# A change to a kernel

A Trainium2 kernel in raw Bass for eight cores. Each change is traced through the code before it is run; then its result is given, and at the end why.

## The inputs

From the reference program:

~~~python
D_MODEL = 1024
BATCH = 1
SEQ = 1024
DEPTH = 1
HEAD_DIM = 64
NSA_HEADS = 8
NSA_KV = 2
SWA_HEADS = 8
SWA_KV = 2
SWA_WINDOW = 128
NSA_CMP_LEN = 32
NSA_CMP_STRIDE = 16
NSA_CMP_HIDDEN = 4 * HEAD_DIM
NSA_SEL_LEN = 64
NSA_TOP_N = 16
NSA_WINDOW = 512
BLOCK_Q = 128
SEL_Q_BLOCK = 64
D_FF = 4 * D_MODEL
LN_EPS = 1e-5
NEG_INF = -1e30
FORCE_SCORE = 1e9
NSA_Q = NSA_HEADS * HEAD_DIM
NSA_KVW = NSA_KV * HEAD_DIM
SWA_Q = SWA_HEADS * HEAD_DIM
SWA_KVW = SWA_KV * HEAD_DIM
IN_SIZES = (NSA_Q, NSA_KVW, NSA_KVW, NSA_KVW, NSA_KVW, NSA_KVW, NSA_KVW, 3 * NSA_HEADS, SWA_Q, SWA_KVW, SWA_KVW, D_MODEL, D_MODEL)
IN_COLS = sum(IN_SIZES)
kernel_name = "nsa_swa_sink_hybrid_deepnorm"
_drawn_inputs = setup_inputs
def setup_inputs(seed: int = 0) -> dict:
    key = jax.random.key(seed)
    ks = jax.random.split(key, 18)
    beta = (8.0 * DEPTH) ** -0.25
    def nrm(k, shape, scale):
        return jax.random.normal(k, shape, jnp.float32) * scale
    return {
        "x": nrm(ks[0], (BATCH, SEQ, D_MODEL), 1.0),
        "w_in": nrm(ks[1], (DEPTH, D_MODEL, IN_COLS), D_MODEL ** -0.5),
        "cmp_pos_k": nrm(ks[2], (DEPTH, NSA_CMP_LEN, HEAD_DIM), 0.02),
        "cmp_w1_k": nrm(ks[3], (DEPTH, NSA_CMP_LEN, HEAD_DIM, NSA_CMP_HIDDEN), (NSA_CMP_LEN * HEAD_DIM) ** -0.5),
        "cmp_w2_k": nrm(ks[4], (DEPTH, NSA_CMP_HIDDEN, HEAD_DIM), NSA_CMP_HIDDEN ** -0.5),
        "cmp_pos_v": nrm(ks[5], (DEPTH, NSA_CMP_LEN, HEAD_DIM), 0.02),
        "cmp_w1_v": nrm(ks[6], (DEPTH, NSA_CMP_LEN, HEAD_DIM, NSA_CMP_HIDDEN), (NSA_CMP_LEN * HEAD_DIM) ** -0.5),
        "cmp_w2_v": nrm(ks[7], (DEPTH, NSA_CMP_HIDDEN, HEAD_DIM), NSA_CMP_HIDDEN ** -0.5),
        "sink_logits": nrm(ks[8], (DEPTH, SWA_HEADS), 0.5),
        "w_branch_a": nrm(ks[9], (DEPTH, NSA_Q, D_MODEL), beta * NSA_Q ** -0.5),
        "w_branch_b": nrm(ks[10], (DEPTH, SWA_Q, D_MODEL), beta * SWA_Q ** -0.5),
        "w_out": nrm(ks[11], (DEPTH, D_MODEL, D_MODEL), beta * D_MODEL ** -0.5),
        "ln1_g": 1.0 + nrm(ks[12], (DEPTH, D_MODEL), 0.02),
        "ln1_b": nrm(ks[13], (DEPTH, D_MODEL), 0.02),
        "w_up": nrm(ks[14], (DEPTH, D_MODEL, D_FF), D_MODEL ** -0.5),
        "w_down": nrm(ks[15], (DEPTH, D_FF, D_MODEL), beta * D_FF ** -0.5),
        "ln2_g": 1.0 + nrm(ks[16], (DEPTH, D_MODEL), 0.02),
        "ln2_b": nrm(ks[17], (DEPTH, D_MODEL), 0.02),
    }
def setup_inputs(seed=0):
    import zlib
    import numpy as np
    out = dict(_drawn_inputs(seed))
    spreads = {}
    factors = {'cmp_pos_k': 8.0,
     'cmp_w1_k': 8.0,
     'cmp_w2_k': 7.933,
     'cmp_pos_v': 8.0,
     'cmp_w1_v': 3.642,
     'sink_logits': 8.0,
     'ln1_g': 2.774,
     'ln2_g': 8.172,
     'ln2_b': 8.219,
     'ln1_b': 6.667}
    for name, (base, spread) in spreads.items():
        noise = np.random.default_rng([zlib.crc32(name.encode()), seed]).standard_normal(out[name].shape)
        drawn = base * np.exp(spread * noise) if base else spread * noise
        out[name] = __import__('jax').numpy.asarray(drawn.astype(out[name].dtype))
    for name, factor in factors.items():
        out[name] = (out[name] * factor).astype(out[name].dtype)
    return out
~~~

## The kernel

This version passes the check below. Parts that the changes do not touch are left out, as marked.

~~~python
from contextlib import ExitStack
import numpy as np
import concourse.bass as bass
from concourse import mybir
F32 = mybir.dt.float32
F32R = mybir.dt.float32r
ALU = mybir.AluOpType
ACT = mybir.ActivationFunctionType
CORES = 8
P = 128
SEQ = 1024
D_MODEL = 1024
HEAD_DIM = 64
HEADS = 8
KV = 2
R = HEADS // KV
CMP_LEN = 32
CMP_STRIDE = 16
CMP_HIDDEN = 4 * HEAD_DIM
# ... lines 20 to 25 left out
BRANCHES = 3
HALF = 512
KT = D_MODEL // P
KB = SEQ // P
OWN = SEQ - P
CB = SEQ // CMP_STRIDE
CT = CMP_LEN * HEAD_DIM // P
# ... lines 33 to 42 left out
X_PARTS = [(0, slice(0, HALF)), (0, slice(HALF, SEQ))] + [(k, slice(0, SEQ)) for k in range(1, KT)]
# ... lines 44 to 60 left out
UNITS = ([(f"kv{i}", 2, 2 * P) for i in range(KT // 2)] + [("kb", KT, P)]
# ... lines 62 to 69 left out
U = {name: n for n, (name, _, _) in enumerate(UNITS)}
INPUT_READ = U["ks"]
LATE = U["branch0"]
LAST = len(UNITS) - 1
# ... lines 74 to 96 stand in the diff
        u = {"kind": kind, "g": g, "number": len(units), "part0": R * len(units), "block0": block, "seg0": seg}
        u["row"] = {"swa": [("swa", SWA0, SWA_KEYS, 0)], "slc": [("slc", 0, SEQ, 0)],
                    "wc": [("win", WIN0, WIN_KEYS, 0), ("cmp", 0, CB, WIN_KEYS)]}[kind]
        u["blocks"] = [(what, k // P, at + k - key0) for what, key0, keys, at in u["row"]
# ... lines 101 to 109 left out
ALL_BLOCKS = [(u, i) for u in ATT for i in range(len(u["blocks"]))]
PT_RING = 4
T_BANKS = (4, 5)
OUT_BANK, GATE_BANK = 6, 7
# ... lines 114 to 121 stand in the diff
PARTS = [(u, r) for u in ATT for r in range(R)]
TURNED_BEFORE = [0, 0, 0, ATT[1]["block0"] + len(ATT[1]["blocks"])] + [u["block0"] + len(u["blocks"]) for u in ATT[2:4]]
def attention_order():
    keys = [sum(n for _, _, n, _ in u["row"]) for u, _ in PARTS]
    work = {"project_kw": [6.4], "project_ks": [5.2] * 2,
            "scores": [0.08 * (len(u["row"]) - 1) + 2 * (n + 64 * (len(u["row"]) - 1)) / 2400 for (u, _), n in zip(PARTS, keys)], "maxima": [0.1 * len(u["row"]) + n / 960 for (u, _), n in zip(PARTS, keys)],
            "exp": [0.28 * len(u["row"]) + n / 1200 for (u, _), n in zip(PARTS, keys)], "sums": [0.07] * len(PARTS),
            "scale": [0.18 * len(u["row"]) + n / 1000 for (u, _), n in zip(PARTS, keys)],
            "turn": [0.43] * BLOCKS, "high": [0.48] * BLOCKS, "low": [0.6] * BLOCKS, "weigh": [0.43] * BLOCKS,
            "out_part": [0.48] * len(STEP_END), "out": [0.7] * len(STEP_END),
            "o_high": [0.27] * len(STEP_END), "o_low": [0.34] * len(STEP_END),
# ... lines 133 to 139 stand in the diff
    engines = {"pe": ("project_kw", "project_ks", "gelu_turn", "compress", "turn", "weigh", "scores", "piece", "branch_b", "branch_a"),
# ... lines 141 to 147 stand in the diff
    def handover(producer, engine):
# ... lines 149 to 160 stand in the diff
        if kind in ("scores", "maxima", "exp", "sums", "scale"):
            u, r = PARTS[n]
            first_slc = u["number"] == KV
            return {"scores": {"maxima": n if n == KV * R else n - 1, "piece": HIDDEN_PIECES, "ks_low": 4 * KV if first_slc else 0,
# ... lines 165 to 167 left out
        if kind in ("turn", "high", "low", "weigh"):
# ... lines 169 to 173 left out
        gate = n - HIDDEN_PIECES
        return {"project_kw": lambda: {"piece": HIDDEN_PIECES, **split(U["kw"], 1)},
# ... lines 176 to 181 left out
                "hidden_out": lambda: {"piece": HIDDEN_PIECES}, "gelu_cube": lambda: {"hidden_out": 1},
                "gelu_tanh": lambda: {"gelu_cube": 1}, "gelu_end": lambda: {"gelu_tanh": 1},
# ... lines 184 to 194 stand in the diff
                "branch_a": lambda: {"branch_b": HEADS, "o_low": KV + 1, **split(U["branch2"], n)}}[kind]()
    ends = {kind: [] for kind in work}
    free = dict.fromkeys(engines, 0.0)
    order = {engine: [] for engine in engines}
    while any(len(ends[kind]) < len(work[kind]) for kind in work):
# ... lines 200 to 207 left out
        _, _, engine, kind, n, start = min(ready)
# ... lines 209 to 213 left out
def layer(nc, x_t, x_own, key_token, query_token, weights, cmp_w2, cmp_pos, sinks, ln, out):
    ctx = ExitStack()
    base = 16512
    def sb(name, at, shape, dt=F32):
        return nc.alloc_sbuf_tensor_at(name, shape, dt, offset=base + int(at * 1024))
    def sem(name):
        return ctx.enter_context(nc.semaphore(name))
# ... lines 221 to 226 left out
    gate = sb("gate", 0.65625, [P, BRANCHES * HEADS])
    pos_t = sb("pos_t", 0.75, [P, 2, CT])
# ... lines 229 to 238 left out
    UNIT = 2 * D_MODEL
    w_raw = [sb(f"w_raw{i}", at, [P, UNIT]) for i, (at, _, _) in enumerate(RAW_RING)]
# ... lines 241 to 243 left out
    xl = sb("xl", 67, [P, KT, SEQ], F32R)
    xh = sb("xh", 99, [P, KT, SEQ], F32R)
# ... lines 246 to 251 left out
    MIXERS = ("swa", "nsa")
# ... lines 253 to 263 left out
    TURNED_TOKENS = P * VALUE_KINDS.count(1)
    V_SLOT = [KV * sum(VALUE_KINDS[:b]) for b in range(KB + 1)]
    v_all = sb("v_all", 169, [P, V_SLOT[KB], 2 * HEAD_DIM], F32R)
# ... lines 267 to 276 stand in the diff
    g_u = sb("g_u", 161, [P, 2 * CMP_HIDDEN])
# ... lines 278 to 285 stand in the diff
    w2 = sb("w2", 206, [P, 2, 3 * HEAD_DIM])
    ln_rows = sb("ln_rows", 107, [P, 4, D_MODEL])
# ... lines 288 to 298 left out
    ps = ctx.enter_context(nc.psum_tensor("ps", [P, 8, HALF], F32))
    def wide(bank):
        return ps[:, bank:bank + 2, :].rearrange("p a b -> p (a b)")
    KC_BANK, VC_BANK, KB_BANK, Q_BANK, HIDDEN_BANK = 0, 2, 4, (5, 6), 7
# ... lines 303 to 306 left out
    VALUES = [((3,), 5), ((4,), 6), ((0, 1, 2), 1), ((5,), 2), ((6,), 0), ((7,), 1)]
# ... lines 308 to 311 left out
    w_loaded = [sem(f"w_loaded{i}") for i in range(len(RAW_RING))]
    w_hi_ready = sem("w_hi_ready")
    w_lo_ready = sem("w_lo_ready")
    unit_done = sem("unit_done")
    x_loaded = [sem(f"x_loaded{part}") for part in range(len(X_PARTS))]
# ... lines 317 to 323 stand in the diff
    edge_ready = sem("edge_ready")
    pos_in = sem("pos_in")
# ... lines 326 to 332 left out
    t_slc_ready = sem("t_slc_ready")
    t_swa_ready = sem("t_swa_ready")
# ... lines 335 to 345 stand in the diff
    q_copied = [sem(f"q_copied_{m}") for m in MIXERS]
    q_turned = sem("q_turned")
# ... lines 348 to 408 left out
    def sum_part(i):
        return ps[:, SUM_BANK[i], 0:SUM_PARTS[i].stop - SUM_PARTS[i].start]
# ... lines 411 to 416 stand in the diff
        return unit(w_lo, RAW_SLOT, n)
    def probs(u):
# ... lines 419 to 427 left out
    def value_block(u, i):
        what, b, _ = u["blocks"][i]
# ... lines 430 to 441 left out
    def halves_of(n):
        tiles = UNITS[n][1]
        return slice(0, tiles // 2), slice(tiles // 2, tiles)
    def value_slots(group):
        blocks, bank = VALUES[group]
# ... lines 447 to 452 left out
    def _(sp):
        def load_unit(n):
            if RAW_BEFORE[n] is not None:
                sp.wait_ge(unit_done, RAW_BEFORE[n] + 1)
            elif n >= LATE:
                sp.wait_ge(row_max, SEGS)
                if RAW_RING[RAW_SLOT[n]][0] != QUERIES_AT:
# ... lines 460 to 479 stand in the diff
            sp.dma_start(out[:, cols], final[:, cols]).then_inc(stored, 16)
        sp.wait_ge(stored, 16 * len(SUM_PARTS))
    @block.gpsimd
    def _(pool):
        pool.dma_start(pos_t[:, :, :], cmp_pos).then_inc(pos_in, 16)
# ... lines 485 to 490 left out
                           fill=1.0, base=0, channel_multiplier=1).then_inc(ident_ready, 1)
        pool.memset(eps[:, :], LN_EPS).then_inc(eps_ready, 1)
# ... lines 493 to 515 stand in the diff
        pool.wait_ge(key_in, 16)
        pool.tensor_scalar(t_slc[:, :], t_slc[:, :], query[:, :], -1.0, ALU.subtract, ALU.mult).then_inc(distance_step, 1)
        pool.wait_ge(distance_step, 1)
        pool.affine_select(out=t_slc[:, :], in_=t_slc[:, :], pattern=[[-1, SEQ]], compare_op=ALU.is_ge,
                           fill=MASKED, base=OWN, channel_multiplier=1).then_inc(t_slc_ready, 1)
# ... lines 521 to 524 left out
        pool.affine_select(out=t_cmp[:, :], in_=t_cmp[:, :], pattern=[[-CMP_STRIDE, CB]], compare_op=ALU.is_ge,
                           fill=MASKED, base=OWN - (CMP_LEN - 1), channel_multiplier=1).then_inc(t_cmp_ready, 1)
        pool.wait_ge(unit_done, U["cmp_w1_3"] + 1)
# ... lines 528 to 534 left out
        def scale(u, r):
# ... lines 536 to 543 left out
        for _, n in ORDER["pool"]:
            scale(*PARTS[n])
    @block.scalar
    def _(act):
        def split(n):
            for half in range(2):
                split_half(n, half)
        def split_half(n, half):
            act.wait_ge(w_loaded[RAW_SLOT[n]], 16 * (RAW_USE[n] + 1))
            done_before = HI_RING[HI_SLOT[n]][3]
            if HI_BEFORE[n] is not None:
                act.wait_ge(unit_done, HI_BEFORE[n] + 1)
            elif done_before:
                act.wait_ge(unit_done, done_before)
            tiles = halves_of(n)[half]
            act.activation(hi_of(n)[:, tiles], unit(w_raw, RAW_SLOT, n)[:, tiles], ACT.Copy).then_inc(w_hi_ready, 1)
        def keys_high(what, bank, copies=range(2 * KV), half=0):
            for copy in copies:
                g, to = divmod(copy, 2)
                rows = slice(g * HEAD_DIM, (g + 1) * HEAD_DIM)
                act.activation(keys_in(k_hi, what, slice(to * HEAD_DIM, (to + 1) * HEAD_DIM), g, half),
                               keys_out(what, bank, rows), ACT.Copy).then_inc(k_hi_ready[what], 1)
        def queries_high(m):
            act.wait_ge(q_turned, MIXERS.index(m) + 1)
            for head in range(HEADS):
                rows = slice((head % 2) * HEAD_DIM, (head % 2 + 1) * HEAD_DIM)
                act.activation(q_st[m][rows, head, :], ps[rows, QT_BANK[m], (head // 2) * P:(head // 2 + 1) * P],
                               ACT.Copy, scale=query_scale(m, head)).then_inc(q_hi_ready, 1)
        def values_high(group):
            if group < len(VALUES) - 1:
                act.wait_ge(v_done, group + 1)
            else:
# ... lines 576 to 614 stand in the diff
            values_high(group)
        def hidden_out():
            act.wait_ge(unit_done, U["cmp_w1_3"] + 1)
            act.activation(g_in[:, :], ps[:, HIDDEN_BANK, :], ACT.Copy).then_inc(hidden_copied, 1)
        def gelu_tanh():
            act.wait_ge(gelu_step, 3)
            act.activation(g_u[:, :], g_t[:, :], ACT.Tanh, scale=float(GELU_IN)).then_inc(tanh_done, 1)
        def gelu_turned():
            act.wait_ge(g_turn_done, 1)
            act.activation(g_turned[:, :, :, :], ps[:, GT_BANK, :].rearrange("p (a b c) -> p a b c", a=2, b=2),
                           ACT.Copy).then_inc(g_turned_ready, 1)
        def compressed_high():
            act.wait_ge(cmp_done, 1)
            act.activation(k_hi["cmp"][:, :, :], ps[:, CMP_BANK, 0:KV * CB].rearrange("p (g c) -> p g c", g=KV),
                           ACT.Copy).then_inc(cmp_hi_ready, 1)
            act.activation(v_cmp[:, :, 0:HEAD_DIM], cmp_values, ACT.Copy).then_inc(cmp_hi_ready, 1)
# ... lines 631 to 639 left out
        def turned_high(t, u, i):
            rows = CB if u["blocks"][i][0] == "cmp" else P
# ... lines 642 to 653 left out
        def output_high(step):
            u = CLOSING[STEP_END[step]]
            tiles = slice(2 * u["g"], 2 * u["g"] + 2)
            act.wait_ge(o_ready, 2 * (step + 1))
            act.activation(o_hi[u["mixer"]][:, tiles, :], o_raw[u["mixer"]][:, tiles, :], ACT.Copy).then_inc(o_hi_ready, 1)
        def gate_out(c):
# ... lines 660 to 663 left out
        for kind, n in ORDER["act"]:
# ... lines 665 to 681 left out
            elif kind == "kw_high":
                act.wait_ge(unit_done, U["kw"] + 1)
# ... lines 684 to 696 left out
                gelu_turned()
            elif kind == "cmp_high":
# ... lines 699 to 706 stand in the diff
            act.wait_ge(merged_turned, half + 1)
            act.activation(turned_hi[:, half * HT:(half + 1) * HT, :],
                           ps[:, MT_BANK + half, :].rearrange("p (t q) -> p t q", t=HT), ACT.Copy).then_inc(mt_hi_ready, 1)
# ... lines 710 to 716 left out
        for q in range(len(QUARTERS)):
            act.wait_ge(h_turned, q + 1)
            act.activation(turned_hi[:, q * QT:(q + 1) * QT, :],
                           ps[:, HT_BANK[q], 0:QUARTER].rearrange("p (t q) -> p t q", t=QT), ACT.Copy).then_inc(ht_hi_ready, 1)
# ... lines 721 to 754 left out
    def _(dve):
        def split(n):
            for half in range(2):
                split_half(n, half)
        def split_half(n, half):
            dve.wait_ge(w_hi_ready, 2 * n + half + 1)
            tiles = halves_of(n)[half]
            dve.tensor_tensor(lo_of(n)[:, tiles], unit(w_raw, RAW_SLOT, n)[:, tiles], hi_of(n)[:, tiles],
                              ALU.subtract).then_inc(w_lo_ready, 1)
        def keys_low(what, bank, copies=range(2 * KV), half=0):
            dve.wait_ge(k_hi_ready[what], 2 * KV * (half + 1))
            for copy in copies:
                g, to = divmod(copy, 2)
                rows = slice(g * HEAD_DIM, (g + 1) * HEAD_DIM)
                dve.tensor_tensor(keys_in(k_lo, what, slice(to * HEAD_DIM, (to + 1) * HEAD_DIM), g, half),
                                  keys_out(what, bank, rows), keys_in(k_hi, what, rows, g, half),
                                  ALU.subtract).then_inc(k_lo_ready[what], 1)
        def queries_low(m):
            dve.wait_ge(q_hi_ready, HEADS * (MIXERS.index(m) + 1))
            for head in range(HEADS):
                rows = slice((head % 2) * HEAD_DIM, (head % 2 + 1) * HEAD_DIM)
                other = slice((1 - head % 2) * HEAD_DIM, (2 - head % 2) * HEAD_DIM)
                dve.scalar_tensor_tensor(out=q_st[m][other, head, :],
                                         in0=ps[rows, QT_BANK[m], (head // 2) * P:(head // 2 + 1) * P],
                                         scalar=query_scale(m, head), in1=q_st[m][rows, head, :],
                                         op0=ALU.mult, op1=ALU.subtract).then_inc(q_lo_ready, 1)
        def values_low(group):
            dve.wait_ge(v_hi_ready, group + 1)
# ... lines 783 to 792 stand in the diff
                split(U["kv0"] + k // 2)
            dve.wait_ge(xh_ready, part + 1)
            dve.tensor_tensor(xl[:, k, cols], x_raw[:, k, cols], xh[:, k, cols], ALU.subtract).then_inc(xl_ready, 1)
        split(U["kb"])
        dve.wait_ge(sinks_in, 16)
# ... lines 798 to 823 stand in the diff
                          ALU.is_ge, ALU.mult).then_inc(absent_blocks, 1)
        dve.wait_ge(seen_ready, 1)
# ... lines 826 to 828 left out
        def gelu_cube():
# ... lines 830 to 832 left out
            dve.tensor_scalar(g_t[:, :], g_t[:, :], 0.044715, 1.0, ALU.mult, ALU.add).then_inc(gelu_step, 1)
            dve.wait_ge(gelu_step, 2)
            dve.tensor_tensor(g_t[:, :], g_t[:, :], g_in[:, :], ALU.mult).then_inc(gelu_step, 1)
        def gelu_end():
            dve.wait_ge(tanh_done, 1)
            dve.tensor_scalar(g_u[:, :], g_u[:, :], 1.0, 0.5, ALU.add, ALU.mult).then_inc(gelu_step, 1)
# ... lines 839 to 848 left out
        def maxima(u, r):
# ... lines 850 to 857 left out
            for s, (what, _, keys, at) in enumerate(u["row"]):
# ... lines 859 to 863 left out
                dve.tensor_tensor_reduce(out=probs(u)[:, r, at:at + keys],
                                         in0=score_row(u["part0"] + r)[:, at + score_skip(u, what):at + score_skip(u, what) + keys],
                                         in1=table[:, :],
                                         scale=slope(u["mixer"], head),
# ... lines 868 to 874 left out
        def turned_low(t, u, i):
            rows = CB if u["blocks"][i][0] == "cmp" else P
# ... lines 877 to 888 left out
        def output_low(step):
            u = CLOSING[STEP_END[step]]
            m, tiles = u["mixer"], slice(2 * u["g"], 2 * u["g"] + 2)
# ... lines 892 to 894 left out
        for kind, n in ORDER["dve"]:
# ... lines 896 to 918 left out
        def branch_done(side, half):
            if half == 0:
                dve.wait_ge(y_half_done, side + 1)
            else:
                dve.wait_ge(unit_done, U["branch0"] + 2 * side + 2)
        dve.wait_ge(sig_ready, 1)
        for half, cols in enumerate(halves):
            branch_done(0, half)
            dve.tensor_tensor(side_b[:, cols], sig[:, cols], ps[:, Y_BANK[0] + half, :], ALU.mult).then_inc(gated, 1)
        def merge(half):
# ... lines 929 to 934 left out
            dve.tensor_tensor(merged[:, cols], merged[:, cols], side_b[:, cols], ALU.add).then_inc(merged_ready, 1)
        def merged_low(half):
            dve.wait_ge(mt_hi_ready, half + 1)
            dve.tensor_tensor(turned_lo[:, half * HT:(half + 1) * HT, :],
# ... lines 939 to 954 stand in the diff
                if i < len(SUM_PARTS) - 1:
                    dve.wait_ge(sum_part_done, (len(SUM_PARTS) - 1) * n + i + 1)
                else:
                    dve.wait_ge(unit_done, done_units)
                dve.scalar_tensor_tensor(out=dst[:, cols], in0=rest[:, cols], scalar=ALPHA, in1=sum_part(i),
                                         op0=ALU.mult, op1=ALU.add).then_inc(z_ready, 1)
# ... lines 961 to 968 left out
        def centre(n, dst, cols):
            dve.scalar_tensor_tensor(out=dst[:, cols], in0=dst[:, cols], scalar=mean_var[:, n, 0:1],
                                     in1=ln_rows[:, 2 * n, cols], op0=ALU.subtract, op1=ALU.mult).then_inc(centred, 1)
# ... lines 972 to 974 left out
        def shift(n, dst, cols, count):
            dve.wait_ge(rstd_ready, n + 1)
            dve.wait_ge(centred, count)
            dve.scalar_tensor_tensor(out=dst[:, cols], in0=dst[:, cols], scalar=rstd[:, n, 1:2],
                                     in1=ln_rows[:, 2 * n + 1, cols], op0=ALU.mult, op1=ALU.add).then_inc(shifted, 1)
        def normed_low(q):
            dve.wait_ge(ht_hi_ready, q + 1)
            dve.tensor_tensor(turned_lo[:, q * QT:(q + 1) * QT, :],
                              ps[:, HT_BANK[q], 0:QUARTER].rearrange("p (t q) -> p t q", t=QT),
                              turned_hi[:, q * QT:(q + 1) * QT, :], ALU.subtract).then_inc(ht_lo_ready, 1)
# ... lines 985 to 993 left out
        normed_low(len(QUARTERS) - 1)
        def hidden_low(j):
# ... lines 996 to 1002 stand in the diff
                split(U[f"up{2 * j + 3}"])
            split(U[f"down{2 * j}"])
# ... lines 1005 to 1019 left out
    def _(pe):
        def product(outs, stat_hi, stat_lo, moving_hi, moving_lo, first, last):
            for n, (stat, moving) in enumerate(((stat_hi, moving_hi), (stat_hi, moving_lo), (stat_lo, moving_hi))):
                for to, columns in zip(outs, range(len(outs))):
                    done = pe.matmul(to, stat, moving[columns], start=first and n == 0, stop=last and n == 2)
            return done
        def weights_ready(n, t):
# ... lines 1027 to 1032 stand in the diff
                tokens = [slice(token0 + i * width, token0 + (i + 1) * width) for i in range(len(outs))]
                done = product(outs, hi_of(n)[:, k, :], lo_of(n)[:, k, :], [xh[:, k, t] for t in tokens],
                               [xl[:, k, t] for t in tokens], k == 0, k == KT - 1)
            return done
        pe.wait_ge(idle_ready, 1)
        for _ in range(8):
            pe.matmul(ps[:, IDLE_BANK, :], idle[:, 0:P], idle[:, :], start=True, stop=True)
        for part, (k, cols) in enumerate(X_PARTS):
            n, t = U["kv0"] + k // 2, k % 2
            edges = [slice(c, c + HALF) for c in range(cols.start, cols.stop, HALF)]
            for kind, bank in enumerate((KC_BANK, VC_BANK)):
                columns = slice(kind * P, (kind + 1) * P)
                outs = [ps[:, bank + c.start // HALF, :] for c in edges]
                for hi_w, hi_x in ((True, True), (False, True), (True, False)):
                    if kind == 0 and hi_x:
                        if hi_w:
                            pe.wait_ge(w_hi_ready, 2 * n + t + 1)
# ... lines 1050 to 1052 left out
                    elif kind == 0:
                        pe.wait_ge(xl_ready, part + 1)
                    for to, c in zip(outs, edges):
                        done = pe.matmul(to, (hi_of if hi_w else lo_of)(n)[:, t, columns], (xh if hi_x else xl)[:, k, c],
                                         start=k == 0 and hi_w and hi_x, stop=k == KT - 1 and not hi_x)
# ... lines 1058 to 1070 stand in the diff
            pe.wait_ge(q_copied[side], 1)
            for j in range(HT):
# ... lines 1073 to 1079 stand in the diff
            done = product([ps[:, VT_BANK, 0:TURNED_TOKENS]], hi_of(n)[:, t, 0:P], lo_of(n)[:, t, 0:P],
                           [xh[:, k, 0:TURNED_TOKENS]], [xl[:, k, 0:TURNED_TOKENS]], k == 0, k == KT - 1)
        done.then_inc(vt_done, 1)
        for group, (blocks, bank) in enumerate(VALUES):
# ... lines 1084 to 1090 stand in the diff
                pe.wait_ge(vt_copied, 1)
                for b in blocks:
# ... lines 1093 to 1099 left out
            for k in range(KT):
# ... lines 1101 to 1103 left out
                if b == KB - 1 and t == KT // 2 - 1:
                    done.then_inc(unit_done, 1)
# ... lines 1106 to 1163 left out
        def turn_probs(t, u, i):
            what, _, at = u["blocks"][i]
            rows = CB if what == "cmp" else P
# ... lines 1167 to 1176 left out
        def weigh_values(t):
            u, i = ALL_BLOCKS[t]
            rows = CB if u["blocks"][i][0] == "cmp" else P
# ... lines 1180 to 1190 left out
        def piece_of_unit(piece):
            n, quarter = PIECE_UNITS[piece // 4], piece % 4
            tiles = UNITS[n][1] // 4
            return n, range(quarter * tiles, (quarter + 1) * tiles)
        def hidden_piece(piece):
            n, tiles = piece_of_unit(piece)
            i = n - U["cmp_w1_0"]
# ... lines 1198 to 1209 stand in the diff
            c, k = divmod(piece - HIDDEN_PIECES, KT)
# ... lines 1211 to 1222 stand in the diff
            side = MIXERS.index(m)
            n, t = U["branch0"] + 2 * side + k // 2, k % 2
# ... lines 1225 to 1231 left out
            if half == 1 and t == 1:
                done.then_inc(unit_done, 1)
            elif half == 0 and k == HEADS // 2 - 1:
                done.then_inc(y_half_done, 1)
        for kind, n in ORDER["pe"]:
# ... lines 1237 to 1270 left out
        for half in range(2):
# ... lines 1272 to 1310 left out
        for _ in range(10):
# ... lines 1312 to 1361 left out
def weight_units(w_in, cmp_w1_k, cmp_w1_v, w_branch_a, w_branch_b, w_out, w_up, w_down):
    def tiles(w, row0, count, col0, cols):
# ... lines 1364 to 1373 left out
    for name, count, cols in UNITS:
# ... lines 1375 to 1377 left out
        kind = name.rstrip("0123456789")
# ... lines 1379 to 1385 left out
        elif kind in ("out", "down"):
# ... lines 1387 to 1391 left out
def kernel(x, w_in, cmp_pos_k, cmp_w1_k, cmp_w2_k, cmp_pos_v, cmp_w1_v, cmp_w2_v, sink_logits,
# ... lines 1393 to 1404 left out
    for core in range(CORES):
        own = slice(core * P, (core + 1) * P)
        places = np.arange(SEQ) + P * (core + 1) - SEQ
# ... lines 1408 to 1422 left out
~~~

## The check

Each version is built for the chip and then run in the instruction-level simulator with its race detector on. The run must end, and the outputs must be finite and agree with the reference within bounds. A version can fail by a data race, a semaphore race, a deadlock, NaN or inf, wrong values, a read of memory that it has not written, or a refusal by the build. The simulator fills memory that was never written with NaN and refuses most reads of bytes that still belong to an earlier tile. The race detector takes semaphore waits and drains, with what follows from them, as order. Queue order serves between TensorE's matmuls and transposes, except in the row-tile case below; on another engine it does not order a compute instruction's write after an earlier compute instruction's read, whatever the distance. It also counts as data races, when nothing orders them, two engines on one PSUM bank and 32-partition quadrant, reads included; two matmuls from different row tiles of one tiling mode into one bank and quadrant; and two Pool instructions in which different Q7 cores both read or both write the same 16 partitions, the cores being counted from each operand's start partition. A wait on an engine's compute instruction covers its earlier compute instructions. Most reads of SBUF or PSUM bytes last written under another tensor's name are refused, padding included.

## Change 1, to the kernel above

~~~diff
--- before.py
+++ after.py
@@ -74,23 +74,25 @@
 QUERIES_AT = 194
 RAW_RING = ([(3 + 8 * i, 0, LAST) for i in range(5)] + [(67, INPUT_READ + 6, LAST), (QUERIES_AT, LATE + 3, LAST)]
             + [(at, LATE + 7, LAST) for at in (75, 83, 91, 99, 131, 177)])
-HI_RING = ([(43 + 8 * i, 0, LAST, 0) for i in range(3)] + [(169 + 8 * i, 0, U["q3"], 0) for i in range(2)]
+HI_RING = ([(43 + 8 * i, 0, LAST, 0) for i in range(3)] + [(169 + 8 * i, 0, U["kb"], 0) for i in range(2)]
            + [(186, LATE + 2, LAST, LATE)] + [(at, U["out2"], LAST, U["out0"]) for at in (123, 139)])
-def ring(places):
-    slots, before, uses, holder, count = [], [], [], {}, {}
-    for n in range(len(UNITS)):
+WHOLE = [n for n, (name, _, _) in enumerate(UNITS) if name.startswith(("q", "cmp_w1", "gate"))]
+SPLIT = [n for n in range(len(UNITS)) if n not in WHOLE]
+def ring(places, members):
+    slots, before, uses, holder, count = {}, {}, {}, {}, {}
+    for n in members:
         usable = [s for s, place in enumerate(places) if place[1] <= n <= place[2]]
         slot = min(usable, key=lambda s: (holder.get(s, -1), s))
-        slots.append(slot)
-        before.append(holder.get(slot))
-        uses.append(count.get(slot, 0))
+        slots[n] = slot
+        before[n] = holder.get(slot)
+        uses[n] = count.get(slot, 0)
         holder[slot] = n
-        count[slot] = uses[-1] + 1
+        count[slot] = uses[n] + 1
     return slots, before, uses
 def low_parts(n, half):
-    return 2 * n + half + 1
-RAW_SLOT, RAW_BEFORE, RAW_USE = ring(RAW_RING)
-HI_SLOT, HI_BEFORE, _ = ring(HI_RING)
+    return 2 * SPLIT.index(n) + half + 1
+RAW_SLOT, RAW_BEFORE, RAW_USE = ring(RAW_RING, range(len(UNITS)))
+HI_SLOT, HI_BEFORE, _ = ring(HI_RING, SPLIT)
 def attention_units():
     units, seg, block = [], 0, 0
     for kind, g in (("swa", 0), ("swa", 1), ("slc", 0), ("wc", 0), ("slc", 1), ("wc", 1)):
@@ -114,8 +116,8 @@
 PIECE_UNITS = [n for n, (name, _, _) in enumerate(UNITS) if name.startswith(("cmp_w1", "gate"))]
 PIECES = 4 * len(PIECE_UNITS)
 HIDDEN_PIECES = 4 * 4
-SPLIT0 = U["cmp_w1_1"]
-BESIDE = [(n, half) for n in range(SPLIT0, U["out0"]) for half in range(2)]
+BESIDE = [(n, half) for n in SPLIT if U["kw"] <= n < U["out2"] for half in range(2)]
+LOADS = list(range(U["gate0"], U["out2"]))
 CLOSING = {u["block0"] + len(u["blocks"]) - 1: u for u in ATT if u["closes"]}
 FIRST_A = 2
 STEP_END = sorted(CLOSING)
@@ -133,7 +135,7 @@
             "ks_high": [0.48] * 4 * KV, "ks_low": [0.6] * 4 * KV, "kw_high": [1.3], "kw_low": [1.6],
             "hidden_out": [0.48], "gelu_cube": [1.7], "gelu_tanh": [0.5], "gelu_end": [1.1], "gelu_turn": [0.43], "exp_table": [1.4], "sigmoid": [2.3, 0.95],
             "gelu_turned": [0.48], "compress": [0.9], "cmp_high": [0.32], "cmp_low": [0.4],
-            "piece": [0.64] * PIECES, "gate_out": [0.48] * 4,
+            "piece": [0.87] * PIECES, "load": [3.0] * len(LOADS), "gate_out": [0.48] * 4,
             "split_high": [UNITS[n][1] * UNITS[n][2] / 2150 for n, _ in BESIDE],
             "split_low": [UNITS[n][1] * UNITS[n][2] / 1800 for n, _ in BESIDE],
             "branch_b": [0.64] * HEADS, "branch_a": [0.64] * FIRST_A}
@@ -141,7 +143,7 @@
                "act": ("out_part", "o_high", "hidden_out", "gelu_tanh", "gelu_turned", "cmp_high", "ks_high", "kw_high",
                        "high", "exp", "gate_out", "exp_table", "sigmoid", "split_high"),
                "dve": ("out", "o_low", "gelu_cube", "gelu_end", "cmp_low", "kw_low", "low", "sums", "maxima", "ks_low",
-                       "split_low"), "pool": ("scale",)}
+                       "split_low"), "pool": ("scale",), "dma": ("load",)}
     eager = {"split_high": -0.3, "split_low": -0.3, "piece": -0.1, "branch_b": -0.1, "branch_a": -0.1,
              "project_kw": -0.2, "project_ks": -0.2}
     engine_of = {kind: engine for engine, kinds in engines.items() for kind in kinds}
@@ -149,12 +151,16 @@
         return 0.2 if "pe" in (engine_of[producer], engine) else 0.14
     def unit_end(n, slot):
         if n is None:
-            return {"piece": PIECES} if HI_RING[slot][3] else {}
+            return {"piece": PIECES} if slot is not None and HI_RING[slot][3] else {}
         if n < U["cmp_w1_0"]:
             return {}
         if n in (U["kw"], U["ks"]):
             return {"project_kw": 1} if n == U["kw"] else {"project_ks": 2}
+        if n >= U["branch2"]:
+            return {"branch_a": FIRST_A}
         return {"piece": 4 * (PIECE_UNITS.index(n) + 1)} if n in PIECE_UNITS else {"branch_b": HEADS}
+    def loaded(n):
+        return {"load": LOADS.index(n) + 1} if n in LOADS else {}
     def split(n, half):
         return {"split_low": sum(part <= (n, half) for part in BESIDE)}
     def needs(kind, n):
@@ -184,11 +190,12 @@
                 "gelu_turn": lambda: {"gelu_end": 1}, "gelu_turned": lambda: {"gelu_turn": 1},
                 "compress": lambda: {"gelu_turned": 1}, "cmp_high": lambda: {"compress": 1},
                 "cmp_low": lambda: {"cmp_high": 1},
-                "piece": lambda: {"project_ks": 2 * (gate >= 0), **split(PIECE_UNITS[n // 4], n % 4 // 2),
+                "piece": lambda: {"project_ks": 2 * (gate >= 0), **loaded(PIECE_UNITS[n // 4]),
                                   "hidden_out": gate >= 0, "gate_out": max(0, gate) // KT},
                 "exp_table": lambda: {"gelu_tanh": 1}, "sigmoid": lambda: {"exp": len(PARTS), "gate_out": 2 * (n + 1)},
                 "gate_out": lambda: {"piece": HIDDEN_PIECES + KT * (n + 1), "compress": 1},
-                "split_high": lambda: unit_end(HI_BEFORE[BESIDE[n][0]], HI_SLOT[BESIDE[n][0]]),
+                "load": lambda: {**unit_end(RAW_BEFORE[LOADS[n]], None), **({"project_ks": 2} if RAW_BEFORE[LOADS[n]] is None else {})},
+                "split_high": lambda: {**unit_end(HI_BEFORE[BESIDE[n][0]], HI_SLOT[BESIDE[n][0]]), **loaded(BESIDE[n][0])},
                 "split_low": lambda: {"split_high": n + 1},
                 "branch_b": lambda: {"piece": PIECES, "maxima": len(PARTS), "o_low": n % (HEADS // 2) // 2 + 1,
                                      **split(U["branch0"] + n % (HEADS // 2) // 2, n % 2)},
@@ -267,10 +274,7 @@
     k_hi["cmp"] = sb("k_hi_cmp", 184, [P, KV, CB], F32R)
     k_lo["cmp"] = sb("k_lo_cmp", 184.5, [P, KV, CB], F32R)
     v_cmp = sb("v_cmp", 185, [CB, KV, 2 * HEAD_DIM], F32R)
-    kcs = [sb(f"kcs{i}", 147 + 4 * i, [P, SEQ]) for i in range(2 * KV)]
     cx_raw = [sb(f"cx_raw{i}", 131 + 8 * i, [P, CT, KV * CB]) for i in range(2)]
-    cx_lo = [sb(f"cx_lo{i}", 131 + 8 * i, [P, CT, KV * CB], F32R) for i in range(2)]
-    cx_hi = [sb(f"cx_hi{i}", 147 + 8 * i, [P, CT, KV * CB], F32R) for i in range(2)]
     vt_rows = sb("vt_rows", 163, [P, TURNED_TOKENS])
     g_in = sb("g_in", 157, [P, 2 * CMP_HIDDEN])
     g_t = sb("g_t", 159, [P, 2 * CMP_HIDDEN])
@@ -278,8 +282,7 @@
     g_out = sb("g_out", 163, [P, 2 * CMP_HIDDEN])
     g_turned = sb("g_turned", 157, [P, 2, 2, P])
     sig = sb("sig", 157, [P, 2 * D_MODEL])
-    xoh = sb("xoh", 186, [P, KT, P], F32R)
-    xol = sb("xol", 190, [P, KT, P], F32R)
+    xo = sb("xo", 186, [P, KT, P])
     q_st = {m: sb(f"q_st_{m}", QUERIES_AT + 4 * i, [P, HEADS, P], F32R) for i, m in enumerate(MIXERS)}
     q_rows = sb("q_rows", 202, [P, 2, HALF])
     t_slc = sb("t_slc", 202, [P, SEQ])
@@ -317,7 +320,7 @@
     idle_ready = sem("idle_ready")
     xh_ready = sem("xh_ready")
     xl_ready = sem("xl_ready")
-    own_copied = sem("own_copied")
+    xo_in = sem("xo_in")
     ident_step = sem("ident_step")
     ident_ready = sem("ident_ready")
     eps_ready = sem("eps_ready")
@@ -335,11 +338,7 @@
     t_win_ready = sem("t_win_ready")
     absent_blocks = sem("absent_blocks")
     t_cmp_ready = sem("t_cmp_ready")
-    kc_staged = sem("kc_staged")
-    vc_staged = sem("vc_staged")
     cx_ready = sem("cx_ready")
-    cx_hi_ready = sem("cx_hi_ready")
-    cx_lo_ready = sem("cx_lo_ready")
     selected_half_done = sem("selected_half_done")
     k_hi_ready = {what: sem(f"k_hi_ready_{what}") for what in KEYS}
     k_lo_ready = {what: sem(f"k_lo_ready_{what}") for what in KEYS}
@@ -411,6 +410,12 @@
     def unit(buffers, slots, n):
         _, tiles, cols = UNITS[n]
         return buffers[slots[n]][:, 0:tiles * cols].rearrange("p (t c) -> p t c", t=tiles)
+    def raw_of(n):
+        return unit(w_raw, RAW_SLOT, n)
+    def block_tokens(kind, g, parity):
+        rows = wide((KC_BANK, VC_BANK)[kind])[g * HEAD_DIM:(g + 1) * HEAD_DIM, :]
+        return bass.AP(tensor=rows.tensor, offset=rows.offset + parity,
+                       ap=[list(rows.ap[0]), [2, CT], [CMP_STRIDE, CB - 1]])
     def hi_of(n):
         return unit(w_hi, HI_SLOT, n)
     def lo_of(n):
@@ -460,20 +465,21 @@
                     sp.wait_ge(values_done, BLOCKS)
             elif n > INPUT_READ:
                 sp.wait_ge(unit_done, INPUT_READ + 1)
-                sp.wait_ge(own_copied, 2)
             sp.dma_start(unit(w_raw, RAW_SLOT, n), weights[n]).then_inc(w_loaded[RAW_SLOT[n]], 16)
         for part, (k, cols) in enumerate(X_PARTS):
             if part == 0 or (k % 2 == 0 and k > 0):
                 load_unit(U["kv0"] + k // 2)
             sp.dma_start(x_raw[:, k, cols], x_t[k][:, cols]).then_inc(x_loaded[part], 16)
-        for n in range(U["kb"], LATE + 4):
+        load_unit(U["kb"])
+        sp.dma_start(xo[:, :, :], x_t[:, :, OWN:SEQ].rearrange("k p s -> p k s")).then_inc(xo_in, 16)
+        for n in range(U["q0"], U["out2"]):
             load_unit(n)
         sp.wait_ge(row_max, SEGS)
         sp.dma_start(xres[:, :], x_own).then_inc(xres_in, 16)
         sp.wait_ge(probs_turned, ATT[5]["block0"])
         for i in range(4):
             sp.dma_start(ln_rows[:, i, :], ln[i].partition_broadcast(P)).then_inc(ln_in[i // 2], 16)
-        for n in range(LATE + 4, len(UNITS)):
+        for n in range(U["out2"], len(UNITS)):
             load_unit(n)
         for part, cols in enumerate(SUM_PARTS):
             sp.wait_ge(shifted, len(QUARTERS) + part + 1)
@@ -493,23 +499,6 @@
         for kind in range(2):
             blocks = cx_raw[kind][:, :, :].rearrange("p t (g c) -> p t g c", g=KV)
             pool.memset(blocks[:, :, :, CB - 1:CB], 0.0).then_inc(edge_ready, 1)
-        pool.wait_ge(xl_ready, len(X_PARTS))
-        pool.tensor_copy(xoh[:, :, :], xh[:, :, OWN:SEQ]).then_inc(own_copied, 1)
-        pool.tensor_copy(xol[:, :, :], xl[:, :, OWN:SEQ]).then_inc(own_copied, 1)
-        pool.wait_ge(pos_in, 16)
-        for kind in range(2):
-            if kind == 0:
-                pool.wait_ge(kc_staged, 2 * KV)
-            else:
-                pool.wait_ge(vc_staged, 2 * KV)
-            for g in range(KV):
-                seq = kcs[KV * kind + g][:, :].rearrange("p (c t two) -> p two t c", t=CT // 2, two=2)
-                for late in range(2):
-                    tiles = slice(late * CT // 2, (late + 1) * CT // 2)
-                    pool.tensor_tensor(cx_raw[kind][:, tiles, g * CB:(g + 1) * CB - 1],
-                                       seq[:, 0, :, late:late + CB - 1],
-                                       pos_t[:, kind, tiles].unsqueeze(2).to_broadcast([P, CT // 2, CB - 1]),
-                                       ALU.add).then_inc(cx_ready, 1)
         pool.wait_ge(q_turned, 2)
         pool.dma_start(t_slc[:, :], key_token.partition_broadcast(P)).then_inc(key_in, 16)
         pool.wait_ge(query_in, 16)
@@ -576,39 +565,26 @@
                 act.wait_ge(unit_done, U["v1"] + 1)
             slots, found = value_slots(group)
             act.activation(v_all[:, slots, 0:HEAD_DIM], found, ACT.Copy).then_inc(v_hi_ready, 1)
-        def blocks_high(kind):
-            act.wait_ge(edge_ready, kind + 1)
-            act.wait_ge(cx_ready, 4 * KV)
-            act.activation(cx_hi[kind][:, :, :], cx_raw[kind][:, :, :], ACT.Copy).then_inc(cx_hi_ready, 1)
         for part, (k, cols) in enumerate(X_PARTS):
             if part == 0 or (k % 2 == 0 and k > 0):
                 split(U["kv0"] + k // 2)
             act.wait_ge(x_loaded[part], 16)
             act.activation(xh[:, k, cols], x_raw[:, k, cols], ACT.Copy).then_inc(xh_ready, 1)
-        for name in ("kb", "q0", "q1"):
-            split(U[name])
-        act.wait_ge(unit_done, U["kb"])
-        for g in range(KV):
-            rows = slice(g * HEAD_DIM, (g + 1) * HEAD_DIM)
-            act.activation(kcs[g][0:HEAD_DIM, :], wide(KC_BANK)[rows, :], ACT.Copy).then_inc(kc_staged, 1)
-            act.activation(kcs[g][HEAD_DIM:P, 0:SEQ - 1], wide(KC_BANK)[rows, 1:SEQ], ACT.Copy).then_inc(kc_staged, 1)
-        for name in ("q2", "q3"):
-            split(U[name])
+        split(U["kb"])
+        split(U["v0"])
         act.wait_ge(unit_done, U["kb"] + 1)
         keys_high("swa", KB_BANK)
-        split(U["v0"])
+        split(U["v1"])
         act.wait_ge(unit_done, U["q1"] + 1)
         act.activation(q_rows[:, 0, :], ps[:, Q_BANK[0], :], ACT.Copy).then_inc(q_copied[0], 1)
-        for name in ("v1", "cmp_w1_0"):
-            split(U[name])
+        act.wait_ge(unit_done, U["q3"] + 1)
+        act.activation(q_rows[:, 1, :], ps[:, Q_BANK[1], :], ACT.Copy).then_inc(q_copied[1], 1)
         act.wait_ge(vt_done, 1)
         act.activation(vt_rows[:, :], ps[:, VT_BANK, 0:TURNED_TOKENS], ACT.Copy).then_inc(vt_copied, 1)
         queries_high("swa")
         for group in range(len(VALUES)):
             if group == 3:
                 queries_high("nsa")
-            if group in (1, 4):
-                blocks_high(group // 4)
             if group == len(VALUES) - 1:
                 act.wait_ge(unit_done, U["v1"] + 1)
                 act.activation(gate[:, :], ps[:, VALUES[group][1], 3 * KVW:VALUE_COLS], ACT.Sigmoid).then_inc(gate_ready, 1)
@@ -699,8 +675,6 @@
                 compressed_high()
             else:
                 split_half(*BESIDE[n])
-        split(U["out0"])
-        split(U["out1"])
         act.wait_ge(exp_warm, 1)
         act.activation(warm[:, :], eps[:, :], ACT.Sqrt).then_inc(sqrt_warm, 1)
         for half in range(2):
@@ -783,10 +757,15 @@
             slots, found = value_slots(group)
             dve.tensor_tensor(v_all[:, slots, HEAD_DIM:2 * HEAD_DIM], found, v_all[:, slots, 0:HEAD_DIM],
                               ALU.subtract).then_inc(v_lo_ready, 1)
-        def blocks_low(kind):
-            dve.wait_ge(cx_hi_ready, kind + 1)
-            dve.tensor_tensor(cx_lo[kind][:, :, :], cx_raw[kind][:, :, :], cx_hi[kind][:, :, :],
-                              ALU.subtract).then_inc(cx_lo_ready, 1)
+        def blocks(kind):
+            dve.wait_ge(pos_in, 16)
+            dve.wait_ge(edge_ready, kind + 1)
+            for g in range(KV):
+                for parity in range(2):
+                    rows = slice(parity * HEAD_DIM, (parity + 1) * HEAD_DIM)
+                    dve.tensor_tensor(cx_raw[kind][rows, :, g * CB:(g + 1) * CB - 1], block_tokens(kind, g, parity),
+                                      pos_t[rows, kind, :].unsqueeze(2).to_broadcast([HEAD_DIM, CT, CB - 1]),
+                                      ALU.add).then_inc(cx_ready, 1)
         dve.memset(idle[:, :], 0.0).then_inc(idle_ready, 1)
         for part, (k, cols) in enumerate(X_PARTS):
             if part == 0 or (k % 2 == 0 and k > 0):
@@ -798,26 +777,16 @@
         dve.tensor_scalar(sink_neg[:, :], sink_row[:, :], -1.0, None, ALU.mult).then_inc(sink_neg_ready, 1)
         dve.wait_ge(query_in, 16)
         dve.tensor_scalar(seen[:, :], query[:, :], float(CMP_LEN - 1), None, ALU.is_ge).then_inc(seen_ready, 1)
-        for name in ("q0", "q1"):
-            split(U[name])
+        split(U["v0"])
         dve.wait_ge(unit_done, U["kb"])
-        for g in range(KV):
-            rows = slice(g * HEAD_DIM, (g + 1) * HEAD_DIM)
-            dve.tensor_copy(kcs[KV + g][0:HEAD_DIM, :], wide(VC_BANK)[rows, :]).then_inc(vc_staged, 1)
-            dve.tensor_copy(kcs[KV + g][HEAD_DIM:P, 0:SEQ - 1], wide(VC_BANK)[rows, 1:SEQ]).then_inc(vc_staged, 1)
-        for name in ("q2", "q3", "v0"):
-            split(U[name])
+        blocks(0)
+        split(U["v1"])
         keys_low("swa", KB_BANK)
-        split(U["v1"])
-        dve.wait_ge(unit_done, U["q3"] + 1)
-        dve.tensor_copy(q_rows[:, 1, :], ps[:, Q_BANK[1], :]).then_inc(q_copied[1], 1)
-        split(U["cmp_w1_0"])
+        blocks(1)
         queries_low("swa")
         for group in range(len(VALUES)):
             if group == 3:
                 queries_low("nsa")
-            if group in (1, 4):
-                blocks_low(group // 4)
             values_low(group)
         dve.wait_ge(t_slc_ready, 1)
         dve.tensor_scalar(t_cmp[:, :], t_slc[:, :].rearrange("p (c t) -> p c t", t=CMP_STRIDE)[:, :, 0], MASKED / 2, MASKED,
@@ -939,16 +908,12 @@
                               ps[:, MT_BANK + half, :].rearrange("p (t q) -> p t q", t=HT),
                               turned_hi[:, half * HT:(half + 1) * HT, :], ALU.subtract).then_inc(mt_lo_ready, 1)
         merge(0)
-        split_half(U["out0"], 0)
         merged_low(0)
-        split_half(U["out0"], 1)
-        split_half(U["out1"], 0)
+        split_half(U["out2"], 0)
         merge(1)
-        split_half(U["out1"], 1)
-        split_half(U["out2"], 0)
+        split_half(U["out2"], 1)
         merged_low(1)
-        split_half(U["out2"], 1)
-        for name in ("out3", "up0"):
+        for name in ("out3", "up0", "up1"):
             split(U[name])
         def moments(n, rest, done_units, dst):
             for i, cols in enumerate(SUM_PARTS):
@@ -996,7 +961,6 @@
             dve.wait_ge(u_hi_ready, j + 1)
             dve.tensor_tensor(u_lo[j % 2][:, :, :], ps[:, UT_BANK[j % 2], :].rearrange("p (t q) -> p t q", t=HT),
                               u_hi[j % 2][:, :, :], ALU.subtract).then_inc(u_lo_ready, 1)
-        split(U["up1"])
         split(U["up2"])
         for j in range(FC):
             if j + 1 < FC:
@@ -1027,6 +991,8 @@
             half, rest = divmod(t, UNITS[n][1] // 2)
             if rest == 0:
                 pe.wait_ge(w_lo_ready, low_parts(n, half))
+        def whole_ready(n):
+            pe.wait_ge(w_loaded[RAW_SLOT[n]], 16 * (RAW_USE[n] + 1))
         def project_keys(n, outs, token0, width):
             for k in range(KT):
                 weights_ready(n, k)
@@ -1058,13 +1024,13 @@
             if t == 1:
                 done.then_inc(unit_done, 1)
         project_keys(U["kb"], [ps[:, KB_BANK, 0:SWA_KEYS]], SWA0, SWA_KEYS).then_inc(unit_done, 1)
+        pe.wait_ge(xo_in, 16)
         for i in range(4):
             n = U["q0"] + i
+            whole_ready(n)
             for t in range(KT // 2):
-                weights_ready(n, t)
                 k = (i % 2) * KT // 2 + t
-                done = product([ps[:, Q_BANK[i // 2], :]], xh[:, k, OWN:SEQ], xl[:, k, OWN:SEQ], [hi_of(n)[:, t, :]],
-                               [lo_of(n)[:, t, :]], k == 0, k == KT - 1)
+                done = pe.matmul(ps[:, Q_BANK[i // 2], :], xo[:, k, :], raw_of(n)[:, t, :], start=k == 0, stop=k == KT - 1)
             done.then_inc(unit_done, 1)
         def turn_queries(m):
             side = MIXERS.index(m)
@@ -1073,7 +1039,7 @@
                 done = pe.transpose(ps[:, QT_BANK[m], j * P:(j + 1) * P], q_rows[:, side, j * P:(j + 1) * P], ident[:, :])
             done.then_inc(q_turned, 1)
         pe.wait_ge(ident_ready, 1)
-        pe.wait_ge(kc_staged, 2 * KV)
+        pe.wait_ge(cx_ready, 2 * KV)
         for k in range(KT):
             n, t = U["v0"] + k // (KT // 2), k % (KT // 2)
             weights_ready(n, t)
@@ -1084,7 +1050,7 @@
             if group < 2:
                 pe.wait_ge(q_copied[group], 1)
             elif group == TURNED_GROUP + 1:
-                pe.wait_ge(vc_staged, 2 * KV)
+                pe.wait_ge(cx_ready, 2 * 2 * KV)
             elif group == TURNED_GROUP + 3:
                 pe.wait_ge(v_lo_ready, TURNED_GROUP + 1)
             if group == TURNED_GROUP:
@@ -1198,12 +1164,12 @@
             kind = i // 2
             if piece == 0:
                 pe.wait_ge(q_lo_ready, 2 * HEADS)
-            pe.wait_ge(cx_lo_ready, kind + 1)
+            pe.wait_ge(cx_ready, 2 * KV * (kind + 1))
+            whole_ready(n)
             for tt in tiles:
-                weights_ready(n, tt)
                 t = (i % 2) * CT // 2 + tt
-                done = product([ps[:, HIDDEN_BANK, kind * CMP_HIDDEN:(kind + 1) * CMP_HIDDEN]], cx_hi[kind][:, t, :],
-                               cx_lo[kind][:, t, :], [hi_of(n)[:, tt, :]], [lo_of(n)[:, tt, :]], t == 0, t == CT - 1)
+                done = pe.matmul(ps[:, HIDDEN_BANK, kind * CMP_HIDDEN:(kind + 1) * CMP_HIDDEN], cx_raw[kind][:, t, :],
+                                 raw_of(n)[:, tt, :], start=t == 0, stop=t == CT - 1)
                 if tt == UNITS[n][1] - 1:
                     done.then_inc(unit_done, 1)
         def gate_piece(piece):
@@ -1211,12 +1177,10 @@
             n, (t,) = piece_of_unit(piece)
             if c == 0 and k == 0:
                 pe.wait_ge(hidden_copied, 1)
-                pe.wait_ge(own_copied, 2)
-            weights_ready(n, t)
+            whole_ready(n)
             if k == 0 and c:
                 pe.wait_ge(gate_copied, c)
-            done = product([ps[:, GATE_BANK, :]], xoh[:, k, :], xol[:, k, :], [hi_of(n)[:, t, :]], [lo_of(n)[:, t, :]],
-                           k == 0, k == KT - 1)
+            done = pe.matmul(ps[:, GATE_BANK, :], xo[:, k, :], raw_of(n)[:, t, :], start=k == 0, stop=k == KT - 1)
             if t == KT // 2 - 1:
                 done.then_inc(unit_done, 1)
         def branch_product(m, half, k):
~~~

### Trace

1. The diff, hunk by hunk.
 - The 169 and 177 slots of `HI_RING` now end at `U["kb"]`. `WHOLE` (q, cmp_w1, gate) and `SPLIT` (the rest) are added, `ring` takes members, and `low_parts` counts through `SPLIT.index(n)`.
 - `BESIDE`, `LOADS`, the schedule's "load" kind and its dependencies are reworked.
 - Buffers: `kcs`, `cx_lo`, `cx_hi`, `xoh` and `xol` go; `xo` (F32, 186 to 190) comes.
 - Semaphores: `own_copied`, `kc_staged`, `vc_staged`, `cx_hi_ready` and `cx_lo_ready` go; `xo_in` comes.
 - `raw_of` and `block_tokens` are added.
 - SP loads `xo` after kb, then the units from q0 to before out2.
 - Pool loses the own copies and the block additions.
 - ACT splits kv, kb, v0, v1, then those in `BESIDE`. It copies both halves of `q_rows`.
 - DVE gains `blocks(kind)`, which reads PSUM banks 0 to 3, and its split order changes.
 - PE uses `whole_ready` and single F32 matmuls for q, cmp_w1 and gate, and waits on `cx_ready` in place of the staged semaphores.

2. Unit numbers. `UNITS` begins with kv0 to kv3 (0 to 3) and kb (4). PE adds to `unit_done` after kb, then after `n = U["q0"] + i` for four units, then in the value groups. ACT waits `unit_done` at `U["q3"] + 1` and `U["v1"] + 1`. The old split order, kb, q0 to q3, v0, v1, matched the old `2 * n + half + 1`. So q0 to q3 are 5 to 8, v0 is 9 and v1 is 10. `SPLIT` starts [0, 1, 2, 3, 4, 9, 10, ...], which makes `SPLIT.index(9)` = 5.

3. High ring. kv0 to kv3 take slots 0 to 3 and kb takes slot 4. For v0 only slots 0, 1 and 2 are usable, so it takes slot 0 with `HI_BEFORE` 0, and ACT waits `unit_done` >= 1. v1 takes slot 1 after kv1. Could `v_all` at 169 overwrite slots 3 and 4 while they are read? `values_high` waits `v_done`, a PE increment later than kb's matmuls, and a wait on an engine's compute instruction covers its earlier compute instructions. No conflict arises.

4. Raw units read whole. `lo_of` is `unit(w_lo, RAW_SLOT, n)` and shares the raw slot number. A WHOLE unit is never passed to `split_half`, so its bytes are the DMA's, under `w_raw`. PE waits `16 * (RAW_USE[n] + 1)` on the slot's semaphore. `xo` is written by one DMA and PE waits `xo_in` >= 16. Stationary and moving operands are both F32 and the output is 512 columns, one bank. These places close.

5. Block addressing. CT = 32*64/128 = 16 and CB = 64. `block_tokens` has offset parity and steps [2, 16] and [16, 63]. The first token is 0, a middle one (t=8, c=31, parity 0) is 512, and the last is 1 + 30 + 992 = 1023, inside the 1024 columns of two banks. The removed path took token 16c + 2t plus one for the upper rows, which is the same value. Is the operand mix legal? One input is PSUM and the other SBUF. The Trainium skill's VectorE page has the start-partition comparison cover SBUF inputs, and here there is one. The PSUM page allows one PSUM tensor input. The last column, 63, comes from Pool's memset, and `blocks` waits `edge_ready`.

6. Counts of `w_hi_ready`. The producer, on ACT, adds one for each half it splits: `act.activation(hi_of(n)[:, tiles], ...).then_inc(w_hi_ready, 1)`. kv0 to kv3 bring it to 8 and kb to 10. ACT now goes straight to v0 and v1, giving 12 and 14. The old code split q0 to q3 in between, for 8 more increments.

7. The consumer, DVE `split_half`, stands outside every hunk: `dve.wait_ge(w_hi_ready, 2 * n + half + 1)`. Does the index still agree?
 - kv0, half 0: waits 1, agrees.
 - kb, half 1: waits 10, agrees with 10.
 - v0, half 0: n = 9, waits 19. ACT's increment for that half is number 11.
 - v1, half 1: waits 22, while ACT's increment is number 14.
 `low_parts` moved to the `SPLIT` index, but this wait still uses the unit number.

8. Can ACT reach 19 by going on? After `split(U["v1"])` ACT waits `unit_done` >= 5, does `keys_high`, waits for q1 and q3 and copies `q_rows`. PE delivers those from `xo` and raw weights without DVE's v0. Next comes `act.wait_ge(vt_done, 1)`. No split lies between, so the count stays at 14. The `BESIDE` splits come only in the `ORDER["act"]` loop, after `values_high`.

9. Can PE supply `vt_done`? After the q units PE waits `ident_ready`, then `pe.wait_ge(cx_ready, 2 * KV)`, i.e. 4. `cx_ready` is added to only in DVE's `blocks(0)`, which follows `split(U["v0"])` in DVE's program; Pool's increments are gone. Past that, `weights_ready(v0, 0)` needs `w_lo_ready` >= `low_parts(9, 0)` = 11, also from DVE's v0 split, with 10 in place. `vt_done` stays 0.

10. The cycle is DVE at `w_hi_ready` >= 19 with 14, ACT at `vt_done` >= 1 with 0, and PE at `cx_ready` >= 4 with 0. Pool stops at `q_turned` >= 2, which PE produces later, and SP stops once its next unit needs a later `unit_done`. No other engine adds to `w_hi_ready` in the printed lines, and no timing changes the counts.

11. Other places, briefly. The early PE wait `w_hi_ready` at `2 * n + t + 1` serves kv0 to kv3 only, where both indices agree. The removed `own_copied` wait in SP guarded Pool's reads of `xh` and `xl` for `xoh` and `xol`, which no longer exist. The schedule bookkeeping is Python run at build time; some of its lines are left out, and the printed ones show no empty ready list.

12. Weighing. Operands, addresses and ring reuse before the stop hold up. The stale unit index in DVE's wait is met on every schedule, at the first split after kb, before `blocks` runs at all. The forecast is a hang in which ACT, DVE and PE wait on one another.

Verdict before the run: it deadlocks (chance of passing: 3 in 100).

### Result

The version deadlocked.

~~~text
DeadlockException: Deadlock detected!
simulate(): machine quiescent with 19 timeline(s) still parked — deadlock:
  core 0 I-1123: parked on SemWait { wait: SyncWait { sync_type: semaphore, id: 113, ant_name: Some("w_hi_ready"), wait_mode: sem_ge_imm, wait_value: Some(19), wait_reg: None }, receive_overhead_ns: 7 }
  core 0 I-1939: parked on SemWait { wait: SyncWait { sync_type: semaphore, id: 146, ant_name: Some("cx_ready"), wait_mode: sem_ge_imm, wait_value: Some(4), wait_reg: None }, receive_overhead_ns: 12 }
  core 0 I-201: parked on SemWait { wait: SyncWait { sync_type: semaphore, id: 115, ant_name: Some("unit_done"), wait_mode: sem_ge_imm, wait_value: Some(10), wait_reg: None }, receive_overhead_ns: 0 }
  core 0 I-337: parked on SemWait { wait: SyncWait { sync_type: semaphore, id: 156, ant_name: Some("q_turned"), wait_mode: sem_ge_imm, wait_value: Some(2), wait_reg: None }, receive_overhead_ns: 8 }
  core 0 I-480: parked on SemWait { wait: SyncWait { sync_type: semaphore, id: 168, ant_name: Some("vt_done"), wait_mode: sem_ge_imm, wait_value: Some(1), wait_reg: None }, receive_overhead_ns: 8 }
[cut]
~~~

## Trying a fix

Steps 6 to 10 found this fault. I-1123 is DVE's wait for `w_hi_ready` at 19, I-1939 is PE's for `cx_ready` at 4, and I-480 is ACT's for `vt_done` at 1. `split_half` needs the `SPLIT` index, which `low_parts` supplies.

~~~diff
--- before.py
+++ after.py
@@ -732,5 +732,5 @@
                 split_half(n, half)
         def split_half(n, half):
-            dve.wait_ge(w_hi_ready, 2 * n + half + 1)
+            dve.wait_ge(w_hi_ready, low_parts(n, half))
             tiles = halves_of(n)[half]
             dve.tensor_tensor(lo_of(n)[:, tiles], unit(w_raw, RAW_SLOT, n)[:, tiles], hi_of(n)[:, tiles],
~~~

The waits for v0 become 11 and 12 and those for v1 13 and 14, the counts that ACT reaches before `vt_done`. The kv and kb values stay as they were. `blocks(0)` can then release PE. The risk is what the hang hid: DVE now splits `up1` before the moments, while ACT's matching split is left out, and the raw-unit matmuls and the reordered loads have not run this far. A pass is more likely than not. Chance of passing: 72 in 100.

The patched version passed the check.

The patched version passed, so DVE now gets past its v0 split and ACT, PE and DVE run to the end in the simulator. The `up1` split before the moments, a risk in the forecast, did no harm there. It was not run on a chip. The forecast's remark that the raw-unit matmuls had not run this far is too wide: those of q0 to q3 ran before the hang, since ACT was parked at `vt_done`, past its wait for q3. The patch cures the fault: it corrects the count in one wait line, for v0 and for every split unit after it, adds no order, and gives up no part of the change. The change's hunks were not tested one by one.

## Why change 1 failed

The deciding rule comes from the code: a wait must name a count that its producer can reach without the waiting engine's later work. Before the change every unit was split, in unit order, on ACT and on DVE, so the unit number was also the split number, and that protected the wait in `split_half`. A chip would be harmed too, likely with a timeout (not run): the Trainium skill's "Debugging Trainium Hangs" page lists an unsatisfiable set of semaphore waits as a cause of hangs.

The trace in hindsight. The forecast of a deadlock was right. Step 7 decided it, and steps 8 to 10 closed the cycle.

Three details of the trace are false, and none touches the verdict. Step 4 gives the output of the F32 matmuls as 512 columns, but the cmp_w1 matmuls write `CMP_HIDDEN` = 256 columns, half a bank. Step 9 says that `cx_ready` is added to only in `blocks(0)`, but `blocks(1)` adds four more, later in DVE's program. Step 8 puts ACT's wait for `unit_done` at 5 and `keys_high` after `split(U["v1"])`, but both stand between `split(U["v0"])` and `split(U["v1"])`; the count at the `vt_done` wait is 14 all the same.

Step 2 inferred the unit numbers from waits, because part of `UNITS` is left out; the message confirms n = 9 for v0. The pass of the patched version supports the conclusions of steps 3 to 5 and 11 in the simulator only, apart from the column count above.

To carry over. When a change takes some units out of a sequence that one semaphore counts, every wait on that semaphore should be recomputed from the new order of increments, including waits in helpers that the diff leaves alone.
